# A change to a kernel

A Trainium2 kernel in Tile. Each change is traced through the code before it is run; then its result is given, and at the end why.

## The inputs

From the reference program:

~~~python
D_MODEL = 2048
BATCH = 1
SEQ = 256
DEPTH = 1
Q_BLOCK = 128
ROPE_THETA = 10000.0
NORM_EPS = 1e-6
MLA_HEADS = 8
MLA_NOPE_DIM = 128
MLA_ROPE_DIM = 64
MLA_V_DIM = 128
MLA_Q_LORA = 512
MLA_KV_LORA = 256
MLA_OUT = MLA_HEADS * MLA_V_DIM
DIFF_HEADS = 4
DIFF_HEAD_DIM = 128
DIFF_V_DIM = 2 * DIFF_HEAD_DIM
DIFF_W = DIFF_HEADS * 2 * DIFF_HEAD_DIM
DIFF_OUT = DIFF_HEADS * DIFF_V_DIM
MIX_WIDTH = MLA_OUT + DIFF_OUT
IN_SPLITS = (MLA_Q_LORA, MLA_KV_LORA, MLA_ROPE_DIM, DIFF_W, DIFF_W, DIFF_W)
IN_WIDTH = sum(IN_SPLITS)
MEM_TOKENS = 256
X_HEADS = 4
X_HEAD_DIM = 128
X_WIDTH = X_HEADS * X_HEAD_DIM
FFN_HIDDEN = int(math.ceil(8 * D_MODEL / 3 / 256) * 256)
kernel_name = "hybrid_mla_diffattn_parallel_heads_encoder"
_drawn_inputs = setup_inputs
def setup_inputs(seed: int = 0) -> dict:
    key = jax.random.key(seed)
    ks = iter(jax.random.split(key, 40))
    def dense(shape):
        return jax.random.normal(next(ks), shape, jnp.float32) * (shape[-2] ** -0.5)
    def gain(n):
        return 1.0 + 0.02 * jax.random.normal(next(ks), (DEPTH, n), jnp.float32)
    x = jax.random.normal(next(ks), (BATCH, SEQ, D_MODEL), jnp.float32)
    mem = jax.random.normal(next(ks), (BATCH, MEM_TOKENS, D_MODEL), jnp.float32)
    offsets = jax.random.randint(next(ks), (BATCH, 1), 0, 1024, dtype=jnp.int32)
    positions = jnp.arange(SEQ, dtype=jnp.int32)[None, :] + offsets
    return {
        "x": x,
        "mem": mem,
        "positions": positions,
        "g_mix": gain(D_MODEL),
        "w_in": dense((DEPTH, D_MODEL, IN_WIDTH)),
        "g_q_lat": gain(MLA_Q_LORA),
        "w_uq": dense((DEPTH, MLA_Q_LORA, MLA_HEADS * (MLA_NOPE_DIM + MLA_ROPE_DIM))),
        "g_kv_lat": gain(MLA_KV_LORA),
        "w_ukv": dense((DEPTH, MLA_KV_LORA, MLA_HEADS * (MLA_NOPE_DIM + MLA_V_DIM))),
        "lambda_q1": 0.1 * jax.random.normal(next(ks), (DEPTH, DIFF_HEAD_DIM), jnp.float32),
        "lambda_k1": 0.1 * jax.random.normal(next(ks), (DEPTH, DIFF_HEAD_DIM), jnp.float32),
        "lambda_q2": 0.1 * jax.random.normal(next(ks), (DEPTH, DIFF_HEAD_DIM), jnp.float32),
        "lambda_k2": 0.1 * jax.random.normal(next(ks), (DEPTH, DIFF_HEAD_DIM), jnp.float32),
        "g_diff_sub": gain(DIFF_V_DIM),
        "w_out": dense((DEPTH, MIX_WIDTH, D_MODEL)),
        "g_xattn": gain(D_MODEL),
        "g_mem": gain(D_MODEL),
        "w_xq": dense((DEPTH, D_MODEL, X_WIDTH)),
        "w_xk": dense((DEPTH, D_MODEL, X_WIDTH)),
        "w_xv": dense((DEPTH, D_MODEL, X_WIDTH)),
        "w_xo": dense((DEPTH, X_WIDTH, D_MODEL)),
        "g_ffn": gain(D_MODEL),
        "w_gate": dense((DEPTH, D_MODEL, FFN_HIDDEN)),
        "w_up": dense((DEPTH, D_MODEL, FFN_HIDDEN)),
        "w_down": dense((DEPTH, FFN_HIDDEN, D_MODEL)),
        "g_final": 1.0 + 0.02 * jax.random.normal(next(ks), (D_MODEL,), jnp.float32),
    }
def setup_inputs(seed=0):
    import zlib
    import numpy as np
    out = dict(_drawn_inputs(seed))
    spreads = {}
    factors = {'g_mix': 2.87,
     'g_q_lat': 8.0,
     'g_kv_lat': 8.0,
     'lambda_q1': 2.891,
     'g_diff_sub': 4.916,
     'g_xattn': 8.0,
     'g_mem': 8.0,
     'g_ffn': 4.186,
     'g_final': 2.716}
    for name, (base, spread) in spreads.items():
        noise = np.random.default_rng([zlib.crc32(name.encode()), seed]).standard_normal(out[name].shape)
        drawn = base * np.exp(spread * noise) if base else spread * noise
        out[name] = __import__('jax').numpy.asarray(drawn.astype(out[name].dtype))
    for name, factor in factors.items():
        out[name] = (out[name] * factor).astype(out[name].dtype)
    return out
~~~

## The kernel

This version passes the check below. Parts that the changes do not touch are left out, as marked.

~~~python
import math
from contextlib import ExitStack
import numpy as np
import concourse.bass as bass
import concourse.tile as tile
from concourse import mybir
from concourse.masks import make_identity
from concourse._compat import with_exitstack
F32 = mybir.dt.float32
F32R = mybir.dt.float32r
BF16 = mybir.dt.bfloat16
I32 = mybir.dt.int32
AF = mybir.ActivationFunctionType
ALU = mybir.AluOpType
AX = mybir.AxisListType
P = 128
S = 256
NT = S // P
D = 2048
KT = D // P
NH = 8
DN = 128
DR = 64
QL = 512
KVL = 256
DH = 4
DD = 128
DV = 256
XH = 4
XD = 128
FF = 5632
NFC = FF // 512
NPC = (FF - 512) // 1024
GU_KINDS = "PPWPWPWP"
G_ORDER, U_ORDER = (0, 1, 2, 3, 4, 5, 6, 7), (0, 2, 1, 4, 3, 6, 5, 7)
OUT_KINDS, OUT_ORDERS = ("PPPPWWPP", "PPPPWWWP"), ((0, 1, 2, 3, 4, 6, 5, 7), (0, 1, 2, 4, 3, 5, 7, 6))
DN_KINDS = "PP" + "PPWW" + ("PPWW" + "PPPW") * (NPC // 2)
DN_LAST = DN_KINDS[:-8] + "P" * 8
PLAIN, SUMS = ((0, 0), (0, 1), (1, 0), (1, 1)), ((0, 1), (0, 0), (1, 1), (1, 0))
EPS = 1e-6
LAMBDA_INIT = 0.8 - 0.6 * math.exp(-0.3 * 0)
RMAGIC = 12582912.0
class Split:
    def __init__(self, h, l):
        self.h, self.l = h, l
    def __getitem__(self, idx):
        return Split(self.h[idx], self.l[idx])
def turn_constants(n=5):
    from fractions import Fraction
    pi = Fraction(314159265358979323846264338327950288419716939937510582097494459, 10**62)
    left = 1 / (2 * pi)
    parts = []
    for _ in range(n):
        e = math.floor(math.log2(abs(float(left))))
        q = Fraction(2) ** (e - 11)
        v = round(left / q) * q
        parts.append(float(v))
        left -= v
    return parts
@with_exitstack
def encoder_block(ctx: ExitStack, tc: tile.TileContext, a, out):
    nc = tc.nc
    PS = bass.MemoryType.PSUM
    const = ctx.enter_context(tc.tile_pool(name="const", bufs=1))
    wp = ctx.enter_context(tc.tile_pool(name="wp", bufs=3))
    act = ctx.enter_context(tc.tile_pool(name="act", bufs=24))
    sb = ctx.enter_context(tc.tile_pool(name="sb", bufs=2))
    small = ctx.enter_context(tc.tile_pool(name="small", bufs=4))
    pacc = ctx.enter_context(tc.tile_pool(name="pacc", bufs=4, space=PS))
    pps = ctx.enter_context(tc.tile_pool(name="pps", bufs=4, space=PS))
    attention = ExitStack()
    early = attention.enter_context(tc.tile_pool(name="early", bufs=1))
    tables = ExitStack()
    tp = tables.enter_context(tc.tile_pool(name="tp", bufs=1))
    def mm(o, l, r, start, stop):
        nc.tensor.matmul(o, l.h, r.h, start=start, stop=False)
        nc.tensor.matmul(o, l.h, r.l, start=False, stop=False)
        nc.tensor.matmul(o, l.l, r.h, start=False, stop=stop)
    last_split, last_cast = [None], [None]
    def split_into(dst, src, scale=None, by_vector=False):
        if scale is None:
            last_cast[0] = nc.scalar.copy(out=dst.h, in_=src).ins
            last_split[0] = nc.vector.tensor_tensor(out=dst.l, in0=src, in1=dst.h.bitcast(F32), op=ALU.subtract).ins
        else:
            if by_vector:
                nc.vector.tensor_scalar(out=dst.h, in0=src, scalar1=scale, scalar2=None, op0=ALU.mult)
            else:
                nc.scalar.activation(dst.h, src, AF.Copy, scale=scale)
            nc.vector.scalar_tensor_tensor(
                out=dst.l, in0=src, scalar=scale, in1=dst.h.bitcast(F32), op0=ALU.mult, op1=ALU.subtract
            )
    def act_tile(shape=(P, 4, S), name="act"):
        return Split(
            act.tile(list(shape), F32R, name=name + "_h", tag="act"),
            act.tile(list(shape), F32R, name=name + "_l", tag="act"),
        )
    def weights(src, fine=False, pool=None, before_k=None, cut=None, raw=None):
        nk, ncols = src.shape[1:]
        begun = raw is not None
        if not begun:
            raw = wp.tile([P, 2048], F32, name="wraw", tag="wraw", bufs=3)
        raw = raw[:, :nk * ncols].rearrange("p (k c) -> p k c", k=nk)
# ... lines 103 to 111 left out
        for k in range(0, nk, step):
# ... lines 113 to 115 left out
            else:
                w = [wp.tile([P, 1024], F32R, name=x, tag=x, bufs=4)[:, :n * ncols].rearrange("p (k c) -> p k c", k=n)
# ... lines 118 to 126 left out
        return ks
    def project(actT, pieces, before=None, fine=0):
        accs = [acc_tile() for _ in range(NT)]
        ncols = pieces[0].shape[2]
        nk = sum(src.shape[1] for src in pieces)
        kt = 0
        for i, src in enumerate(pieces):
            if before is not None:
                before(i)
            for w in weights(src, i < fine):
                x = actT(kt)
                for tt in range(NT):
                    mm(accs[tt][:, :ncols], x[tt] if isinstance(x, tuple) else x[:, tt * P:(tt + 1) * P], w,
                       start=kt == 0, stop=kt == nk - 1)
                kt += 1
        return accs
    nat_pool = [early, 7]
    def nat(name):
        pool, bufs = nat_pool
        return pool.tile([P, 512], F32, name=name, tag="nat", bufs=bufs)
    banks = [(pacc, "acc"), (pps, "ps")]
    def acc_tile(name="acc"):
        pool, tag = banks[0]
        return pool.tile([P, 512], F32, name=name, tag=tag)
    def ps_tile(name):
        pool, tag = banks[1]
        return pool.tile([P, 512], F32, name=name, tag=tag)
    def rstd_of(ms, eps, name):
        cols = ms.shape[-1]
        r = small.tile([P, cols], F32, name=name, tag=name, bufs=2)
        nc.vector.tensor_scalar(out=r, in0=ms, scalar1=eps, scalar2=None, op0=ALU.add)
        nc.gpsimd.tensor_tensor(out=r, in0=r, in1=mhalf[:, :cols], op=ALU.pow)
        return r
    def meansq(src, dst, cols, n):
        junk = sb.tile([P, 512], BF16, name="junk", tag="junk", bufs=1)
        nc.scalar.activation(junk[:, :cols], src, AF.Square, scale=n ** -0.5, accum_out=dst)
    sum_pool = []
    def pair_raw(src):
        raw = wp.tile([P, 2048], F32, name="wraw", tag="wraw", bufs=3)
        raw = raw.rearrange("p (b c) -> p b c", b=4)
        tc.keep_in_program_order(nc.sync.dma_start(out=raw, in_=src))
        return raw
    def w_tile(n=2, pool=None):
        pool, tags, bufs = (wp, ("wh", "wl"), 4) if pool is None else (pool, ("wh2", "wl2"), 1)
        return Split(*[pool.tile([P, 1024], F32R, name=x, tag=x, bufs=bufs)[:, :n * 512].rearrange(
            "p (b c) -> p b c", b=n) for x in tags])
    def split_blocks(src, pool=None):
        w = w_tile(src.shape[1], pool)
        split_into(w, src)
        return w
    class Pair:
        def __init__(self, plain=None, forms=None):
            self.plain, self.forms = plain, forms
        def at(self, k, tt):
            return self.plain[:, k, tt * P:(tt + 1) * P] if self.forms is None else self.forms[:, 2 * tt + k, :]
    def summed_pair(a0, a1, in_psum=False):
        f = act_tile((P, 8, P), name="forms")
        s = nat("sums").rearrange("p (n t) -> p n t", n=4)
        a21 = a1[:, 0, :]
        if in_psum:
            a21 = nat("a21")[:, :P]
            nc.scalar.copy(out=a21, in_=a1[:, 0, :])
        nc.vector.tensor_tensor(out=s[:, 0, :], in0=a21, in1=a1[:, 1, :], op=ALU.subtract)
        nc.vector.tensor_tensor(out=s[:, 1, :], in0=a0[:, 0, :], in1=s[:, 0, :], op=ALU.subtract)
        nc.vector.tensor_tensor(out=s[:, 2, :], in0=a0[:, 0, :], in1=a21, op=ALU.subtract)
        nc.vector.tensor_tensor(out=s[:, 3, :], in0=a0[:, 1, :], in1=s[:, 1, :], op=ALU.subtract)
        split_into(f[:, 0:2, :], a0)
        split_into(f[:, 2:4, :], a1)
        split_into(f[:, 4:8, :], s)
        return Pair(forms=f)
    def wide_project(pairs, src, order, kinds, leave, join, closed=(0, 1), before=None):
        accs = [[acc_tile() for _ in range(2)] for _ in range(NT)]
        used = [[False] * 2 for _ in range(NT)]
        summed = [i for i in order if kinds[i] == "W"]
        plain = [i for i in order if i not in summed]
        Q = {}
        for n, i in enumerate(order):
            stop = n == len(order) - 1
            if before is not None:
                before(n)
            raw = pair_raw(src[i])
            if i not in summed:
                w = [split_blocks(raw[:, 2 * k:2 * k + 2, :]) for k in range(2)]
                for tt in range(NT):
                    for oc in range(2):
                        for k in range(2):
                            ends = stop or i == plain[-1] and tt == oc == 1
                            mm(accs[tt][oc], pairs[i].at(k, tt), w[k][:, oc, :], not used[tt][oc],
                               ends and k == 1 and oc in closed)
                            used[tt][oc] = True
                continue
            if i == summed[0]:
                Q = {q: ps_tile(f"q{q}") for q in (1, 5, 7, 6)}
            b11 = split_blocks(raw[:, 1:3, :])
            if sum_pool:
                t = sum_pool[0].tile([P, 4, 512], F32, name="tsum", tag="tsum", bufs=1)
                nc.vector.tensor_tensor(out=t[:, 0:2, :], in0=raw[:, 1:3, :],
                                        in1=raw[:, 0:1, :].to_broadcast([P, 2, 512]), op=ALU.add)
                t13 = split_blocks(t[:, 0:2, :])
                b21 = split_blocks(raw[:, 3:4, :])
                nc.vector.tensor_tensor(out=t[:, 2, :], in0=t[:, 0, :], in1=raw[:, 2, :], op=ALU.add)
                nc.vector.tensor_tensor(out=t[:, 3, :], in0=t[:, 2, :], in1=raw[:, 3, :], op=ALU.add)
                t24 = split_blocks(t[:, 2:4, :], sum_pool[0])
            else:
                b21 = split_blocks(raw[:, 3:4, :])
                t = [soft.tile([P, 512], F32, name="tsum", tag="e", bufs=4) for _ in range(4)]
                t13, t24 = [], []
                for n, (x, y) in enumerate(((raw[:, 1, :], raw[:, 0, :]), (raw[:, 2, :], raw[:, 0, :]),
                                            (t[0], raw[:, 2, :]), (t[2], raw[:, 3, :]))):
                    nc.vector.tensor_tensor(out=t[n], in0=x, in1=y, op=ALU.add)
                    if n < 2:
                        w = Split(*[wp.tile([P, 1024], F32R, name=x, tag=x, bufs=4)[:, :512] for x in ("wh", "wl")])
                    else:
                        w = Split(*[soft.tile([P, 512], F32R, name=x, tag=x, bufs=2) for x in ("pT_h", "pT_l")])
                    split_into(w, t[n])
                    (t13 if n < 2 else t24).append(w)
            own = i == summed[0], i == summed[-1]
            t1, t3, t2, t4 = [t[:, j, :] for t in (t13, t24) for j in range(2)] if sum_pool else t13 + t24
            A11, A12, A21, A22, S5, S6, S7, S3 = [pairs[i].forms[:, n, :] for n in range(8)]
            mm(Q[1], A11, b11[:, 0, :], *own)
            mm(accs[0][1], S3, b11[:, 1, :], False, stop)
            mm(Q[5], S5, t1, *own)
            mm(Q[7], S7, t3, *own)
            mm(accs[0][0], A12, b21[:, 0, :], False, stop)
            mm(Q[6], S6, t2, *own)
            mm(accs[1][0], A22, t4, False, stop)
            if i == summed[-1]:
                leave(Q)
        for tt in range(NT):
            for oc in closed:
                join(tt, oc, accs[tt][oc])
        banks.reverse()
        return accs
    def wide_result(pairs, src, order, kinds):
        res = []
        def leave(Q):
            res[:] = [act.tile([P, 2, 512], F32, name=f"res{tt}", tag="act") for tt in range(NT)]
            q1, x, v, y = res[0][:, 0, :], res[0][:, 1, :], res[1][:, 0, :], res[1][:, 1, :]
            nc.scalar.copy(out=q1, in_=Q[1])
            nc.vector.tensor_tensor(out=v, in0=Q[6], in1=q1, op=ALU.subtract)
            nc.vector.tensor_tensor(out=x, in0=Q[5], in1=v, op=ALU.add)
            nc.vector.tensor_tensor(out=v, in0=v, in1=Q[7], op=ALU.subtract)
            nc.vector.tensor_tensor(out=y, in0=Q[5], in1=v, op=ALU.add)
        def join(tt, oc, acc):
            r = res[tt][:, oc, :]
            nc.vector.tensor_tensor(out=r, in0=acc, in1=r, op=ALU.subtract if (tt, oc) == (1, 0) else ALU.add)
        wide_project(pairs, src, order, kinds, leave, join)
        return res
    def wide_add(pairs, src, order, kinds, oc0, done=None, closed=(0, 1), before=None):
        def x(tt, oc):
            return x_res[tt][:, (oc0 + oc) * 512:(oc0 + oc + 1) * 512]
        def leave(Q):
            v, u = nat("v"), nat("u")
            nc.scalar.copy(out=u, in_=Q[1])
            nc.vector.tensor_tensor(out=v, in0=Q[6], in1=u, op=ALU.subtract)
            nc.vector.tensor_tensor(out=x(0, 0), in0=x(0, 0), in1=Q[1], op=ALU.add)
            nc.vector.tensor_tensor(out=u, in0=Q[5], in1=v, op=ALU.add)
            nc.vector.tensor_tensor(out=v, in0=v, in1=Q[7], op=ALU.subtract)
            nc.vector.tensor_tensor(out=x(1, 1), in0=x(1, 1), in1=Q[5], op=ALU.add)
            nc.vector.tensor_tensor(out=x(0, 1), in0=x(0, 1), in1=u, op=ALU.add)
            nc.vector.tensor_tensor(out=x(1, 0), in0=x(1, 0), in1=v, op=ALU.subtract)
            nc.vector.tensor_tensor(out=x(1, 1), in0=x(1, 1), in1=v, op=ALU.add)
        def join(tt, oc, acc):
            nc.vector.tensor_tensor(out=x(tt, oc), in0=x(tt, oc), in1=acc, op=ALU.add)
            if done is not None:
                done(tt, oc0 + oc)
        return wide_project(pairs, src, order, kinds, leave, join, closed, before)
    LAT = KVL + DR
    lat_raw = wp.tile([P, 2048], F32, name="wraw", tag="wraw", bufs=3)
# ... lines 296 to 299 left out
    first = small.tile([P, 25], F32, name="first", bufs=1)[:, :1]
    nc.scalar.copy(out=first, in_=warm[:, :1])
    warm = warm.bitcast(BF16)
    wps = pps.tile([P, 512], F32, name="wps", tag="ps")
    for n in [512] * 8 + [256] * 3:
        nc.tensor.matmul(wps[:, :n], warm[:, :P], warm[:, :n], start=True, stop=True)
    gains = const.tile([P, 74], F32, name="gains")
    g_mix, g_q, g_kv = gains[:, 0:16], gains[:, 16:20], gains[:, 20:22]
    g_x, g_m, g_f = gains[:, 22:38], gains[:, 38:54], gains[:, 54:70]
    NF = DR // 2 + DD // 2
    posi = early.tile([P, NT], I32, name="posi")
    invf = early.tile([P, NF], F32, name="invf")
    ident = const.tile([P, P], F32, name="ident")
    make_identity(nc, ident)
    mhalf = const.tile([P, 8], F32, name="mhalf")
    nc.gpsimd.memset(mhalf, -0.5)
    class Transposed:
        def __init__(self, src, g, name, first=None):
            self.src, self.g, self.name, self.pieces, self.first = src, g, name, [], first
        def load(self, i, k=0, n=4):
            if k == 0:
                self.pieces.append(act_tile(name=self.name))
            t = self.pieces[i]
            raw = act.tile([P, 4, S], F32, name="xraw", tag="act")
            tc.keep_in_program_order(nc.sync.dma_start(out=raw[:, :n, :], in_=self.src[i, :, k:k + n, :]))
            if i == k == 0 and self.first is not None:
                self.first()
            for j in range(n):
                kt = 4 * i + k + j
                split_into(t[:, k + j, :], raw[:, j, :], self.g[:, kt:kt + 1], self.first is not None and kt == 0)
        def load_one(self, kt):
            self.load(kt // 4, kt % 4, 1)
        def __call__(self, kt):
            return self.pieces[kt // 4][:, kt % 4, :]
    x_res = [const.tile([P, D], F32, name=f"xres{tt}") for tt in range(NT)]
    xss = small.tile([P, NT, 4], F32, name="xss", tag="xss", bufs=1)
# ... lines 336 to 340 left out
    for i in range(8):
# ... lines 342 to 350 left out
        for k, w in enumerate(weights(a["w_in_lat"][i], one_by_one,
                                      before_k=lambda k: one_by_one and x0T.load_one(2 * i + k),
                                      cut=QL if i == 0 else None, raw=lat_raw if i == 0 else None)):
            xk = x0T(2 * i + k)
            for tt in range(NT):
                x = xk[:, tt * P:(tt + 1) * P]
                mm(acc_q[tt], x, w[:, :QL], i + k == 0, i == 7 and k == 1)
                mm(acc_kv[tt][:, :LAT], x, w[:, QL:], i + k == 0, i == 7 and k == 1)
    posf = early.tile([P, NT], F32, name="posf")
    nc.gpsimd.tensor_copy(out=posf, in_=posi)
    ang = tp.tile([P, NT, NF], F32, name="ang")
    for tt in range(NT):
        nc.gpsimd.tensor_scalar(out=ang[:, tt, :], in0=invf, scalar1=posf[:, tt:tt + 1], scalar2=None, op0=ALU.mult)
    a1r = tp.tile([P, NT, NF], F32R, name="a1r")
    nc.gpsimd.tensor_copy(out=a1r, in_=ang)
    a1 = a1r.bitcast(F32)
    a2 = tp.tile([P, NT, NF], F32, name="a2")
    nc.gpsimd.tensor_tensor(out=a2, in0=ang, in1=a1, op=ALU.subtract)
    turns = tp.tile([P, NT, NF], F32, name="turns")
    prod = tp.tile([P, NT, NF], F32, name="prod")
    def less_whole(dst, src):
        nc.gpsimd.tensor_scalar(out=ang, in0=src, scalar1=RMAGIC, scalar2=-RMAGIC, op0=ALU.add, op1=ALU.add)
        nc.gpsimd.tensor_tensor(out=dst, in0=src, in1=ang, op=ALU.subtract)
    cs = turn_constants()
    terms = [(a1, cs[4]), (a2, cs[3]), (a1, cs[3]), (a2, cs[2]), (a1, cs[2]), (a2, cs[1]), (a1, cs[1]), (a2, cs[0]),
             (a1, cs[0])]
    for n, (part, c) in enumerate(terms):
        dst = turns if n == 0 else prod
        nc.gpsimd.tensor_scalar(out=dst, in0=part, scalar1=c, scalar2=None, op0=ALU.mult)
        if n >= 4:
            less_whole(prod, prod)
        if n:
            nc.gpsimd.tensor_tensor(out=turns, in0=turns, in1=prod, op=ALU.add)
    less_whole(turns, turns)
    nc.gpsimd.tensor_scalar(out=prod, in0=turns, scalar1=0.25, scalar2=None, op0=ALU.add)
    less_whole(prod, prod)
    def rope(dst, src, c_t, s_t, heads, half):
        n = heads * 2 * half
        sv = src.rearrange("p (g t f) -> p g t f", g=heads, t=2)
        dv = dst.rearrange("p (g t f) -> p g t f", g=heads, t=2)
        tmp = nat("ropetmp")
        tv = tmp[:, :n].rearrange("p (g t f) -> p g t f", g=heads, t=2)
        for h in range(2):
            nc.vector.tensor_tensor(out=tv[:, :, h, :], in0=sv[:, :, 1 - h, :],
                                    in1=s_t[:, h, :].unsqueeze(1).to_broadcast([P, heads, half]), op=ALU.mult)
            nc.vector.tensor_tensor(out=dv[:, :, h, :], in0=sv[:, :, h, :],
                                    in1=c_t[:, h, :].unsqueeze(1).to_broadcast([P, heads, half]), op=ALU.mult)
        nc.vector.tensor_tensor(out=dst, in0=dst, in1=tmp[:, :n], op=ALU.add)
    def transposed(dst, src, tt, n, gain=None, raw=None):
        pt = ps_tile("pt")
        for j in range(n):
            nc.tensor.transpose(out=pt[:, j * P:(j + 1) * P], in_=src[:, j * P:(j + 1) * P], identity=ident)
        pv = pt[:, :n * P].rearrange("p (j t) -> p j t", t=P)
        if gain is not None:
            g = nat("gT").rearrange("p (j t) -> p j t", t=P) if raw is None else raw[:, :, tt * P:(tt + 1) * P]
            nc.vector.tensor_tensor(out=g[:, :n, :], in0=pv, in1=gain.unsqueeze(2).to_broadcast([P, n, P]),
                                    op=ALU.mult)
            pv = g[:, :n, :]
        split_into(dst[:, :n, tt * P:(tt + 1) * P], pv)
    def rms_rows(c, src, tt, width, n, name):
        nc.vector.tensor_scalar(out=c[:, :width], in0=src[:, :width], scalar1=rstd1[:, tt:tt + 1], scalar2=None,
                                op0=ALU.mult)
        ss = small.tile([P, 1], F32, name="ss", tag="ss")
        meansq(c[:, :n], ss, n, n)
        r = rstd_of(ss, EPS, name)
        nc.vector.tensor_scalar(out=c[:, :n], in0=c[:, :n], scalar1=r, scalar2=None, op0=ALU.mult)
    def diff_project(half, which):
        return project(x0T, [w_in[2 * which + half, i] for i in range(4)])
    cqT = act_tile(name="cqT")
    lat = act_tile(name="lat")
    ckvT, krT = lat[:, 0:2, :], lat[:, 2:4, :]
    for tt in range(NT):
        for c in range(4):
            meansq(x_res[tt][:, c * 512:(c + 1) * 512], xss[:, tt, c:c + 1], 512, D)
    xs1 = small.tile([P, NT], F32, name="xs1", tag="xs1", bufs=1)
    nc.vector.reduce_sum(out=xs1, in_=xss, axis=AX.X)
    rstd1 = rstd_of(xs1, EPS, "rstd1")
    two_pi = float(np.nextafter(np.float32(2 * math.pi), np.float32(0)))
    cosr = early.tile([P, NT, 2, DR // 2], F32, name="cosr")
    sinr = early.tile([P, NT, 2, DR // 2], F32, name="sinr")
    cosd = early.tile([P, NT, 2, DD // 2], F32, name="cosd")
    sind = early.tile([P, NT, 2, DD // 2], F32, name="sind")
    def latents_normalized():
        cqs = [nat("cq") for _ in range(NT)]
        for tt in range(NT):
            rms_rows(cqs[tt], acc_q[tt], tt, QL, QL, "rq")
        with tc.issue_after(last_cast[0]):
            for c_t, s_t, f0, f1 in ((cosr, sinr, 0, DR // 2), (cosd, sind, DR // 2, NF)):
                for h in range(2):
                    nc.scalar.activation(s_t[:, :, h, :], turns[:, :, f0:f1], AF.Sin, scale=two_pi if h else -two_pi)
                    nc.scalar.activation(c_t[:, :, h, :], prod[:, :, f0:f1], AF.Sin, scale=two_pi)
        for t in (cosd, sind):
            for tt in range(NT):
                nc.gpsimd.tensor_scalar(out=t[:, tt], in0=t[:, tt], scalar1=rstd1[:, tt:tt + 1], scalar2=None,
                                        op0=ALU.mult)
        ckvs = [nat("ckv") for _ in range(NT)]
        for tt in range(NT):
            rms_rows(ckvs[tt], acc_kv[tt], tt, KVL + DR, KVL, "rkv")
        for tt in range(NT):
            transposed(cqT, cqs[tt], tt, 4, g_q)
        for tt in range(NT):
# ... lines 452 to 461 left out
    soft = soft_pool.enter_context(tc.tile_pool(name="soft", bufs=2))
    soft.tile([P, 16], F32, name="gap", bufs=1)
    def diff_rope(acc):
        t = act_tile(name="dT")
        for tt in range(NT):
            n = nat("dn")
            rope(n, acc[tt], cosd[:, tt], sind[:, tt], 4, 64)
            transposed(t, n, tt, 4)
        return t
    def values(accs, r=None, n=512):
        t = act_tile((P, NT, 512), name="val")
        for tt in range(NT):
            split_into(t[:, tt, :n], accs[tt][:, :n], None if r is None else r[:, tt:tt + 1])
        return t
    def stationary(wk, xT, nk, name):
        t = act_tile(name=name)
        for hp in range(2):
            ps = ps_tile(name)
            for j in range(2):
                h = hp * 2 + j
                for kt in range(nk):
                    mm(ps[:, j * S:(j + 1) * S], wk[kt][:, h * P:(h + 1) * P], xT[:, kt, :],
                       kt == 0, kt == nk - 1)
            split_into(t[:, 2 * hp:2 * hp + 2, :], ps.rearrange("p (j t) -> p j t", j=2))
        return t
# ... lines 487 to 489 left out
    for tt in range(NT):
# ... lines 491 to 494 left out
    for hg in range(2):
# ... lines 496 to 499 left out
        kT.append(stationary(weights(a["w_ukv_k"][hg]), ckvT, 2, "kT"))
        vv.append(values(project(lambda kt: ckvT[:, kt, :], [a["w_ukv_v"][hg]])))
    mla_split = last_split[0]
    def scores(qs, ks):
        ps = ps_tile("psc")
        for tt in range(NT):
            for n, (q, k) in enumerate(zip(qs, ks)):
                mm(ps[:, tt * S:(tt + 1) * S], q[:, tt * P:(tt + 1) * P], k, n == 0, n == len(qs) - 1)
        return ps.rearrange("p (t k) -> p t k", t=NT)
    def softmax_parts(ps, scale):
        nm = small.tile([P, NT], F32, name="nm", tag="nm", bufs=4)
        nc.vector.tensor_reduce(out=nm, in_=ps, axis=AX.X, op=ALU.max, negate=True)
        nc.vector.tensor_scalar(out=nm, in0=nm, scalar1=scale, scalar2=None, op0=ALU.mult)
        e = soft.tile([P, NT, S], F32, name="e", tag="e", bufs=4)
        ssum = small.tile([P, NT], F32, name="ssum", tag="ssum", bufs=4)
        for tt in range(NT):
            nc.scalar.activation(e[:, tt, :], ps[:, tt, :], AF.Exp, bias=nm[:, tt:tt + 1], scale=scale,
                                 accum_out=ssum[:, tt:tt + 1])
        r = small.tile([P, NT], F32, name="rs", tag="rs", bufs=4)
        nc.vector.reciprocal(out=r, in_=ssum)
        return e, r
    def prob_T(p, t=None):
        pt = ps_tile("ppt")
        for kt in range(NT):
            for tt in range(NT):
                nc.tensor.transpose(out=pt[:, kt * S + tt * P:kt * S + (tt + 1) * P],
                                    in_=p[:, tt, kt * P:(kt + 1) * P], identity=ident)
        if t is None:
            t = Split(soft.tile([P, NT, S], F32R, name="pT_h", tag="pT_h", bufs=2),
                      soft.tile([P, NT, S], F32R, name="pT_l", tag="pT_l", bufs=2))
        split_into(t, pt.rearrange("p (k q) -> p k q", k=NT))
        return t
    def softmax(ps, scale):
        e, r = softmax_parts(ps, scale)
        for tt in range(NT):
            nc.vector.tensor_scalar(out=e[:, tt, :], in0=e[:, tt, :], scalar1=r[:, tt:tt + 1], scalar2=None,
                                    op0=ALU.mult)
        return e
    def heads_out(dst, pTs, v, h):
        po = ps_tile("po")
        for j in range(2):
            for kt in range(NT):
                mm(po[:, j * S:(j + 1) * S], v[:, kt, (h + j) * P:(h + j + 1) * P], pTs[j][:, kt, :],
                   kt == 0, kt == NT - 1)
        split_into(dst, po.rearrange("p (j t) -> p j t", j=2))
    mixT = []
    for hg in range(2):
        t = act_tile(name="mixT")
        mixT.append(t)
        for hp in range(2):
            ps = [scores([qT[hg][:, h, :], qrT[:, 2 * hg + hp, :]], [kT[hg][:, h, :], krT[:, h % 2, :]])
                  for h in (2 * hp, 2 * hp + 1)]
            pTs = [prob_T(softmax(s, (DN + DR) ** -0.5)) for s in ps]
            heads_out(t[:, 2 * hp:2 * hp + 2, :], pTs, vv[hg], 2 * hp)
    lamv = nat("lamv").rearrange("p (n f) -> p n f", n=4)
    tc.keep_in_program_order(nc.sync.dma_start(out=lamv, in_=a["lam"].partition_broadcast(P)))
    nc.gpsimd.tensor_tensor(out=lamv[:, 0::2, :], in0=lamv[:, 0::2, :], in1=lamv[:, 1::2, :], op=ALU.mult)
    ldot = const.tile([P, 2], F32, name="ldot")
    nc.vector.reduce_sum(out=ldot, in_=lamv[:, 0::2, :], axis=AX.X)
    lexp = const.tile([P, 2], F32, name="lexp")
    nc.scalar.activation(lexp, ldot, AF.Exp)
    neg_lam = const.tile([P, 1], F32, name="neg_lam")
    nc.vector.scalar_tensor_tensor(out=neg_lam, in0=lexp[:, 1:2], scalar=-LAMBDA_INIT, in1=lexp[:, 0:1],
                                   op0=ALU.add, op1=ALU.subtract)
    gdb = early.tile([P, DV], F32, name="gdb")
    tc.keep_in_program_order(nc.sync.dma_start(out=gdb, in_=a["g_diff_sub"].partition_broadcast(P)))
    nc.gpsimd.tensor_scalar(out=gdb, in0=gdb, scalar1=1.0 - LAMBDA_INIT, scalar2=None, op0=ALU.mult)
    def diff_probs(dq, dk):
        probs = []
        for hh in range(2):
            (e1, r1), (e2, r2) = [
                softmax_parts(scores([dq[:, 2 * hh + c, :]], [dk[:, 2 * hh + c, :]]), DD ** -0.5) for c in range(2)]
            nr2 = small.tile([P, NT], F32, name="nr2", tag="nr2")
            nc.vector.tensor_scalar(out=nr2, in0=r2, scalar1=neg_lam, scalar2=None, op0=ALU.mult)
            for tt in range(NT):
                nc.vector.tensor_scalar(out=e1[:, tt, :], in0=e1[:, tt, :], scalar1=r1[:, tt:tt + 1], scalar2=None,
                                        op0=ALU.mult)
                nc.vector.scalar_tensor_tensor(out=e1[:, tt, :], in0=e2[:, tt, :], scalar=nr2[:, tt:tt + 1],
                                               in1=e1[:, tt, :], op0=ALU.mult, op1=ALU.add)
            probs.append(e1)
        return probs
    def diff_heads(probs, dv, kinds):
        plain = act_tile(name="diffT") if "P" in kinds else None
        pTs = [prob_T(p) for p in probs]
        pos = [ps_tile("pod") for _ in range(2)]
        for hh in range(2):
            for tt in range(NT):
                for kt in range(NT):
                    mm(pos[hh][:, tt * DV:(tt + 1) * DV], pTs[hh][:, kt, tt * P:(tt + 1) * P],
                       dv[:, kt, hh * DV:(hh + 1) * DV], kt == 0, kt == NT - 1)
        ons = []
        for po in pos:
            ss = small.tile([P, NT], F32, name="ssd", tag="ssd")
            for tt in range(NT):
                meansq(po[:, tt * DV:(tt + 1) * DV], ss[:, tt:tt + 1], DV, DV)
            r = rstd_of(ss, 1e-5, "rd")
            on = nat("on")
            for tt in range(NT):
                nc.vector.scalar_tensor_tensor(out=on[:, tt * DV:(tt + 1) * DV], in0=po[:, tt * DV:(tt + 1) * DV],
                                               scalar=r[:, tt:tt + 1], in1=gdb, op0=ALU.mult, op1=ALU.mult)
            ons.append(on)
        pairs = []
        for hh, on in enumerate(ons):
            pt = ps_tile("pdt")
            for e in range(2):
                for tt in range(NT):
                    nc.tensor.transpose(out=pt[:, e * S + tt * P:e * S + (tt + 1) * P],
                                        in_=on[:, tt * DV + e * P:tt * DV + (e + 1) * P], identity=ident)
            pt = pt.rearrange("p (e t) -> p e t", e=2)
            if kinds[hh] == "W":
                pairs.append(summed_pair(pt[:, :, :P], pt[:, :, P:], True))
            else:
                m = plain[:, 2 * hh:2 * hh + 2, :]
                split_into(m, pt)
                pairs.append(Pair(m))
        return pairs
    def add_out(accs, oc):
        for tt in range(NT):
            xs = x_res[tt][:, oc * 512:(oc + 1) * 512]
            nc.vector.tensor_tensor(out=xs, in0=xs, in1=accs[tt], op=ALU.add)
    with tc.issue_after(mla_split):
        dq0 = diff_rope(acc_dq)
    dk0 = diff_rope(diff_project(0, 1))
    dv0 = values(diff_project(0, 2), rstd1)
    probs = diff_probs(dq0, dk0)
    diff = diff_heads(probs, dv0, OUT_KINDS[1][4:6])
    dq1 = diff_rope(diff_project(1, 0))
    dk1 = diff_rope(diff_project(1, 1))
    probs = diff_probs(dq1, dk1)
    dv1 = values(diff_project(1, 2), rstd1)
    diff += diff_heads(probs, dv1, OUT_KINDS[1][6:])
    def column_T(t, oc, tt, gain, ssq, raw=None):
        xs = x_res[tt][:, oc * 512:(oc + 1) * 512]
        transposed(t, xs, tt, 4, gain[:, 4 * oc:4 * oc + 4], raw)
        meansq(xs, ssq[:, tt, oc:oc + 1], 512, D)
    def rstd_of_sums(ssq, name):
        s1 = small.tile([P, NT], F32, name=name + "s1", tag=name + "s1", bufs=1)
        nc.vector.reduce_sum(out=s1, in_=ssq, axis=AX.X)
        return rstd_of(s1, EPS, name + "r")
    mix = [Pair(t[:, k:k + 2, :]) for t in mixT for k in (0, 2)] + diff
    mT = Transposed(a["memT"], g_m, "mT")
    x1p = []
    x1ss = small.tile([P, NT, 4], F32, name="x1ss", tag="x1ss", bufs=1)
    late = [(0, 6), (0, 7), (1, 1)]
    for h in range(2):
        wide_add(mix, a["w_out"][h], OUT_ORDERS[h], OUT_KINDS[h], 2 * h,
                 before=lambda n: (h, n) in late and mT.load(late.index((h, n))))
    def x1_column(oc):
        x1p.append(act_tile(name="x1T"))
        for tt in range(NT):
            column_T(x1p[oc], oc, tt, g_x, x1ss)
    def x1T(kt):
        return x1p[kt // 4][:, kt % 4, :]
    acc = project(mT, [a["w_xk"][i] for i in range(4)], before=lambda i: x1_column(i - 1) if i else mT.load(3))
    x1_column(3)
    rstdx = rstd_of_sums(x1ss, "x1T")
    mss = small.tile([P, NT, 4], F32, name="mss", tag="mss", bufs=1)
    for tt in range(NT):
        for c in range(2):
            mn = act.tile([P, 1024], F32, name="mn", tag="act")
# ... lines 660 to 662 left out
    ms1 = small.tile([P, NT], F32, name="ms1", tag="ms1", bufs=1)
    nc.vector.reduce_sum(out=ms1, in_=mss, axis=AX.X)
    rstdm = rstd_of(ms1, EPS, "rstdm")
    xkT = act_tile(name="xkT")
    for tt in range(NT):
        n = nat("xk")
        nc.vector.tensor_scalar(out=n, in0=acc[tt], scalar1=rstdm[:, tt:tt + 1], scalar2=None, op0=ALU.mult)
        transposed(xkT, n, tt, 4)
    acc = project(x1T, [a["w_xq"][i] for i in range(4)])
    xqT = act_tile(name="xqT")
    for tt in range(NT):
        n = nat("xq")
        nc.vector.tensor_scalar(out=n, in0=acc[tt], scalar1=rstdx[:, tt:tt + 1], scalar2=None, op0=ALU.mult)
        transposed(xqT, n, tt, 4)
    pxT = [act_tile(name="pxT") for _ in range(2)]
    ps = [scores([xqT[:, h, :]], [xkT[:, h, :]]) for h in range(XH)]
    for h in range(XH):
        prob_T(softmax(ps[h], XD ** -0.5), pxT[h // 2][:, h % 2 * 2:h % 2 * 2 + 2, :])
    xv = values(project(mT, [a["w_xv"][i] for i in range(4)]), rstdm)
    xoT = act_tile(name="xoT")
    for half in range(2):
        heads_out(xoT[:, 2 * half:2 * half + 2, :], [pxT[half][:, 0:2, :], pxT[half][:, 2:4, :]], xv, 2 * half)
    x2raw, x2p = [], []
    x2ss = small.tile([P, NT, 4], F32, name="x2ss", tag="x2ss", bufs=1)
    for oc in range(4):
        accs = project(lambda kt: xoT[:, kt, :], [a["w_xo"][oc, 0]])
        x2p.append(act_tile(name="x2T"))
        x2raw.append(act.tile([P, 4, S], F32, name="x2T_f", tag="act"))
        for tt in range(NT):
            xs = x_res[tt][:, oc * 512:(oc + 1) * 512]
            nc.vector.tensor_tensor(out=xs, in0=xs, in1=accs[tt], op=ALU.add)
            column_T(x2p[oc], oc, tt, g_f, x2ss, x2raw[oc])
    rstdf = rstd_of_sums(x2ss, "x2T")
    def x2T(kt):
        return x2p[kt // 4][:, kt % 4, :]
    soft_pool.close()
    attention.close()
    wsum = ctx.enter_context(tc.tile_pool(name="wsum", bufs=1))
    sum_pool.append(wsum)
    nat_pool[:] = wsum, 5
    def normalized_pairs():
        rb = nat("rb")
        rps = ps_tile("rps")
        for tt in range(NT):
            nc.vector.tensor_copy(out=rb[:, tt * P:(tt + 1) * P], in_=rstdf[:, tt:tt + 1].to_broadcast([P, P]))
            nc.tensor.transpose(out=rps[:, tt * P:(tt + 1) * P], in_=rb[:, tt * P:(tt + 1) * P], identity=ident)
        rrow = nat("rrow")
        nc.scalar.copy(out=rrow[:, :S], in_=rps[:, :S])
        for xr in x2raw:
            nc.vector.tensor_tensor(out=xr, in0=xr, in1=rrow[:, :S].unsqueeze(1).to_broadcast([P, 4, S]), op=ALU.mult)
        pairs = []
        t, n = None, 4
        for i, kind in enumerate(GU_KINDS):
            xr = x2raw[i // 2][:, i % 2 * 2:i % 2 * 2 + 2, :]
            if kind == "P":
                if n == 4 and "P" in GU_KINDS[i + 1:]:
                    t, n = act_tile(name="x2n"), 0
                elif n == 4:
                    t = Split(*[wsum.tile([P, 2, S], F32R, name="odd" + x, tag="odd" + x, bufs=1) for x in "hl"])
                    n = 0
                split_into(t[:, n:n + 2, :], xr)
                pairs.append(Pair(t[:, n:n + 2, :]))
                n += 2
            else:
                pairs.append(summed_pair(xr[:, :, :P], xr[:, :, P:]))
        return pairs
    def narrow_chunk(c):
        ga = project(x2T, [a["w_gate0"][0, i] for i in range(4)])
        xn = normalized_pairs()
        ua = project(x2T, [a["w_up0"][0, i] for i in range(4)])
        t = act_tile(name="hT")
        for tt in range(NT):
            r = rstdf[:, tt:tt + 1]
            sg = nat("sg")
            nc.scalar.activation(sg, ga[tt], AF.Silu, scale=r)
            h = nat("h")
            nc.vector.scalar_tensor_tensor(out=h, in0=ua[tt], scalar=r, in1=sg, op0=ALU.mult, op1=ALU.mult)
            transposed(t, h, tt, 4)
        return [Pair(t[:, 0:2, :]), Pair(t[:, 2:4, :])], xn
    def wide_chunk(c, kinds):
        g = wide_result(xn, a["w_gate"][c], G_ORDER, GU_KINDS)
        for tt in range(NT):
# ... lines 745 to 749 left out
        if kinds[2] == "P":
            spare = Split(*[wsum.tile([P, 2, S], F32R, name="hT2" + x, tag="hT2" + x, bufs=1) for x in "hl"])
        pts = []
        for oc in range(2):
# ... lines 754 to 769 left out
    fss = small.tile([P, NT, 7], F32, name="fss", tag="fss", bufs=1)
# ... lines 771 to 773 left out
    for gi, (chunks, order) in enumerate(groups):
# ... lines 775 to 779 left out
        src = [a["w_dn"][h, pair0:pair0 + len(hp)] for h in range(2)]
# ... lines 781 to 786 left out
        gfb = [act.tile([P, 1024], F32, name="gfb", tag="act") for _ in range(2)]
        for c in range(2):
            nc.gpsimd.dma_start(out=gfb[c], in_=a["g_final"][:, c * 1024:(c + 1) * 1024].partition_broadcast(P))
        def final_square(tt, oc):
            meansq(x_res[tt][:, oc * 512:(oc + 1) * 512], fss[:, tt, oc:oc + 1], 512, D)
        def final_gain(tt, oc):
            xs = x_res[tt][:, oc * 512:(oc + 1) * 512]
            nc.vector.tensor_tensor(out=xs, in0=xs, in1=gfb[oc // 2][:, oc % 2 * 512:(oc % 2 + 1) * 512], op=ALU.mult)
        def xT(kt):
            return tuple(hp[kt // 2].at(kt % 2, tt) for tt in range(NT))
        wide_add(hp, src[0], order, kinds, 0, final_square)
        accs = wide_add(hp, src[1], (0, 1, 2, 3, 4), DN_LAST[-8:], 2, closed=(1,))
        summed_up = last_split[0]
        kts = [2 * i + k for i in (5, 6, 7) for k in range(2)]
        kt = 0
# ... lines 802 to 810 left out
        add_out([accs[tt][0] for tt in range(NT)], 2)
        for tt in range(NT):
# ... lines 813 to 816 left out
        oc = 3
        for tt in range(NT):
# ... lines 819 to 827 left out
            rf = small.tile([P, 1], F32, name="rf", tag="rf")
# ... lines 829 to 835 left out
            nc.vector.scalar_tensor_tensor(out=xr[:, 1536:], in0=xr[:, 1536:], scalar=rf, in1=gfb[1][:, 512:],
                                           op0=ALU.mult, op1=ALU.mult)
            nc.vector.tensor_scalar(out=xr[:, 1280:1536], in0=xr[:, 1280:1536], scalar1=rf, scalar2=None,
                                    op0=ALU.mult)
            nc.sync.dma_start(out=orow[:, 1280:], in_=xr[:, 1280:])
def _pieces(w, ncols=512, nk=4):
    k, n = w.shape
    return w.reshape(k // (nk * P), nk, P, n // ncols, ncols).transpose(3, 0, 2, 1, 4)
def _pairs(w, order):
    k, n = w.shape
    b = w.reshape(k // 256, 2, P, n // 1024, 2, 512).transpose(3, 0, 2, 1, 4, 5)
    return np.stack([np.stack([b[:, i, :, r, c] for r, c in (SUMS if kind == "W" else PLAIN)], axis=2)
                     for i, kind in enumerate(order)], axis=1)
def _by_partition(v):
    return v.reshape(-1, P).T
def _lay_out(i):
# ... lines 852 to 861 left out
    arrays = {
# ... lines 863 to 867 left out
        "invf": invf[None],
        "gains": gains,
        "lam": lam[None],
        "g_diff_sub": i["g_diff_sub"],
        "g_final": i["g_final"][None],
        "w_in": _pieces(w_in[:, QL + KVL + DR:]),
        "w_in_lat": _pieces(w_in[:, :QL + KVL + DR], QL + KVL + DR, 2)[0],
        "w_uq_r": _pieces(uq[:, :, DN:].reshape(QL, -1))[0, 0],
        "w_uq_n": _pieces(uq[:, :, :DN].reshape(QL, -1))[:, 0],
        "w_ukv_k": _pieces(ukv[:, :, :DN].reshape(KVL, -1), nk=2)[:, 0],
        "w_ukv_v": _pieces(ukv[:, :, DN:].reshape(KVL, -1), nk=2)[:, 0],
        "w_out": np.concatenate([_pairs(i["w_out"][0][:, 1024 * h:1024 * h + 1024], OUT_KINDS[h]) for h in range(2)]),
        "w_xq": _pieces(i["w_xq"][0])[0],
        "w_xk": _pieces(i["w_xk"][0])[0],
        "w_xv": _pieces(i["w_xv"][0])[0],
        "w_xo": _pieces(i["w_xo"][0]),
        "w_gate0": _pieces(i["w_gate"][0][:, :512]),
        "w_up0": _pieces(i["w_up"][0][:, :512]),
        "w_gate": _pairs(i["w_gate"][0][:, 512:], GU_KINDS),
        "w_up": _pairs(i["w_up"][0][:, 512:], GU_KINDS),
        "w_dn": np.concatenate([_pairs(i["w_down"][0][:, :1024], DN_KINDS), _pairs(i["w_down"][0][:, 1024:], DN_LAST)]),
        "w_down": _pieces(i["w_down"][0][-768:, 1024:], nk=2),
    }
    return {k: np.ascontiguousarray(v) for k, v in arrays.items()}
def kernel(**inputs):
    import concourse.bacc as _bacc
    from concourse.bass_utils import run_bass_kernel_spmd as _run
    nc = _bacc.Bacc("TRN2", target_bir_lowering=False, num_devices=1)
    arrays = _lay_out({k: np.asarray(v) for k, v in inputs.items()})
    aps = {
        n: nc.dram_tensor(f"in_{n}", v.shape, mybir.dt.from_np(v.dtype), kind="ExternalInput").ap()
        for n, v in arrays.items()
    }
    out = nc.dram_tensor("out_0", (S, D), F32, kind="ExternalOutput").ap()
    with tile.TileContext(nc, schedule_with_timeline_sim=True) as tc:
        encoder_block(tc, aps, out)
    r = _run(nc, [{f"in_{n}": v for n, v in arrays.items()}], core_ids=[0])
    return r.results[0]["out_0"].reshape(1, S, D)
~~~

## The check

Each version is built for the chip and then run in the instruction-level simulator with its race detector on. The run must end, and the outputs must be finite and agree with the reference within bounds. A version can fail by a data race, a semaphore race, a deadlock, NaN or inf, wrong values, a read of memory that it has not written, or a refusal by the build. The simulator fills memory that was never written with NaN and refuses most reads of bytes that still belong to an earlier tile. Tile gives a tile its slot at its first write; tiles of one tag take their slots in the order in which the code first writes them, while other ready work may be reordered; a deadlock over slots is found when the kernel is built. The race detector takes semaphore waits and drains, with what follows from them, as order. Queue order serves between TensorE's matmuls and transposes, except in the row-tile case below; on another engine it does not order a compute instruction's write after an earlier compute instruction's read, whatever the distance. It also counts as data races, when nothing orders them, two engines on one PSUM bank and 32-partition quadrant, reads included; two matmuls from different row tiles of one tiling mode into one bank and quadrant; and two Pool instructions in which different Q7 cores both read or both write the same 16 partitions, the cores being counted from each operand's start partition. A wait on an engine's compute instruction covers its earlier compute instructions. Most reads of SBUF or PSUM bytes last written under another tensor's name are refused, padding included.

## Change 1, to the kernel above

~~~diff
--- before.py
+++ after.py
@@ -34,6 +34,7 @@
 GU_KINDS = "PPWPWPWP"
 G_ORDER, U_ORDER = (0, 1, 2, 3, 4, 5, 6, 7), (0, 2, 1, 4, 3, 6, 5, 7)
 OUT_KINDS, OUT_ORDERS = ("PPPPWWPP", "PPPPWWWP"), ((0, 1, 2, 3, 4, 6, 5, 7), (0, 1, 2, 4, 3, 5, 7, 6))
+XO_KINDS = "PW"
 DN_KINDS = "PP" + "PPWW" + ("PPWW" + "PPPW") * (NPC // 2)
 DN_LAST = DN_KINDS[:-8] + "P" * 8
 PLAIN, SUMS = ((0, 0), (0, 1), (1, 0), (1, 1)), ((0, 1), (0, 0), (1, 1), (1, 0))
@@ -396,15 +397,19 @@
             nc.vector.tensor_tensor(out=dv[:, :, h, :], in0=sv[:, :, h, :],
                                     in1=c_t[:, h, :].unsqueeze(1).to_broadcast([P, heads, half]), op=ALU.mult)
         nc.vector.tensor_tensor(out=dst, in0=dst, in1=tmp[:, :n], op=ALU.add)
-    def transposed(dst, src, tt, n, gain=None, raw=None):
+    def transposed(dst, src, tt, n, gain=None, raw=None, by_scalar=False):
         pt = ps_tile("pt")
         for j in range(n):
             nc.tensor.transpose(out=pt[:, j * P:(j + 1) * P], in_=src[:, j * P:(j + 1) * P], identity=ident)
         pv = pt[:, :n * P].rearrange("p (j t) -> p j t", t=P)
         if gain is not None:
             g = nat("gT").rearrange("p (j t) -> p j t", t=P) if raw is None else raw[:, :, tt * P:(tt + 1) * P]
-            nc.vector.tensor_tensor(out=g[:, :n, :], in0=pv, in1=gain.unsqueeze(2).to_broadcast([P, n, P]),
-                                    op=ALU.mult)
+            if by_scalar:
+                for j in range(n):
+                    nc.scalar.activation(g[:, j, :], pv[:, j, :], AF.Copy, scale=gain[:, j:j + 1])
+            else:
+                nc.vector.tensor_tensor(out=g[:, :n, :], in0=pv, in1=gain.unsqueeze(2).to_broadcast([P, n, P]),
+                                        op=ALU.mult)
             pv = g[:, :n, :]
         split_into(dst[:, :n, tt * P:(tt + 1) * P], pv)
     def rms_rows(c, src, tt, width, n, name):
@@ -541,7 +546,11 @@
             for kt in range(NT):
                 mm(po[:, j * S:(j + 1) * S], v[:, kt, (h + j) * P:(h + j + 1) * P], pTs[j][:, kt, :],
                    kt == 0, kt == NT - 1)
-        split_into(dst, po.rearrange("p (j t) -> p j t", j=2))
+        po = po.rearrange("p (j t) -> p j t", j=2)
+        if dst is None:
+            return summed_pair(po[:, :, :P], po[:, :, P:], True)
+        split_into(dst, po)
+        return Pair(dst)
     mixT = []
     for hg in range(2):
         t = act_tile(name="mixT")
@@ -630,7 +639,7 @@
     diff += diff_heads(probs, dv1, OUT_KINDS[1][6:])
     def column_T(t, oc, tt, gain, ssq, raw=None):
         xs = x_res[tt][:, oc * 512:(oc + 1) * 512]
-        transposed(t, xs, tt, 4, gain[:, 4 * oc:4 * oc + 4], raw)
+        transposed(t, xs, tt, 4, gain[:, 4 * oc:4 * oc + 4], raw, raw is not None)
         meansq(xs, ssq[:, tt, oc:oc + 1], 512, D)
     def rstd_of_sums(ssq, name):
         s1 = small.tile([P, NT], F32, name=name + "s1", tag=name + "s1", bufs=1)
@@ -679,18 +688,18 @@
     for h in range(XH):
         prob_T(softmax(ps[h], XD ** -0.5), pxT[h // 2][:, h % 2 * 2:h % 2 * 2 + 2, :])
     xv = values(project(mT, [a["w_xv"][i] for i in range(4)]), rstdm)
-    xoT = act_tile(name="xoT")
-    for half in range(2):
-        heads_out(xoT[:, 2 * half:2 * half + 2, :], [pxT[half][:, 0:2, :], pxT[half][:, 2:4, :]], xv, 2 * half)
+    xoT = act_tile(name="xoT")[:, 0:2, :]
+    xo = [heads_out([xoT, None][half], [pxT[half][:, 0:2, :], pxT[half][:, 2:4, :]], xv, 2 * half)
+          for half in range(2)]
     x2raw, x2p = [], []
     x2ss = small.tile([P, NT, 4], F32, name="x2ss", tag="x2ss", bufs=1)
+    wide_add(xo, a["w_xo2"], (1, 0), XO_KINDS, 0)
     for oc in range(4):
-        accs = project(lambda kt: xoT[:, kt, :], [a["w_xo"][oc, 0]])
+        if oc >= 2:
+            add_out(project(lambda kt: tuple(xo[kt // 2].at(kt % 2, tt) for tt in range(NT)), [a["w_xo"][oc - 2, 0]]), oc)
         x2p.append(act_tile(name="x2T"))
         x2raw.append(act.tile([P, 4, S], F32, name="x2T_f", tag="act"))
         for tt in range(NT):
-            xs = x_res[tt][:, oc * 512:(oc + 1) * 512]
-            nc.vector.tensor_tensor(out=xs, in0=xs, in1=accs[tt], op=ALU.add)
             column_T(x2p[oc], oc, tt, g_f, x2ss, x2raw[oc])
     rstdf = rstd_of_sums(x2ss, "x2T")
     def x2T(kt):
@@ -880,7 +889,8 @@
         "w_xq": _pieces(i["w_xq"][0])[0],
         "w_xk": _pieces(i["w_xk"][0])[0],
         "w_xv": _pieces(i["w_xv"][0])[0],
-        "w_xo": _pieces(i["w_xo"][0]),
+        "w_xo2": _pairs(i["w_xo"][0][:, :1024], XO_KINDS)[0],
+        "w_xo": _pieces(i["w_xo"][0][:, 1024:]),
         "w_gate0": _pieces(i["w_gate"][0][:, :512]),
         "w_up0": _pieces(i["w_up"][0][:, :512]),
         "w_gate": _pairs(i["w_gate"][0][:, 512:], GU_KINDS),
~~~

### Trace

1. The diff, hunk by hunk.
 - `XO_KINDS = "PW"`: a new string, pair 0 plain and pair 1 summed.
 - `transposed`: a flag `by_scalar`. The gain multiply becomes four ScalarE activations from bank `pt` into `g[:, j, :]`.
 - `heads_out`: with `dst is None` it returns `summed_pair(..., True)`, otherwise `Pair(dst)`. This touches tag `act` (forms) and tag `nat` (sums, a21).
 - `column_T`: passes `raw is not None` as the flag.
 - Cross attention: `xoT` is cut to `[:, 0:2, :]`, `xo` is a list of two pairs, and `wide_add(xo, a["w_xo2"], (1, 0), XO_KINDS, 0)` covers output columns 0 to 1023. `project` plus `add_out` cover columns 1024 to 2047.
 - `_lay_out`: `w_xo2` through `_pairs`, `w_xo` cut to the last 1024 columns.

2. ScalarE gain. `nc.scalar.activation(g[:, j, :], pv[:, j, :], AF.Copy, scale=gain[:, j:j + 1])` reads 128 fp32 columns of PSUM and writes SBUF; the scale is a [P, 1] operand. `gain` is `gain[:, 4 * oc:4 * oc + 4]` of `g_f`, 16 columns, so for oc=3 it spans 12 to 15. The Trainium skill's ScalarE page states that scale may be a per-partition pointer operand and that PSUM operands are allowed. For tt=1, `raw[:, :, 128:256]` is [P, 4, 128], and j runs over 0 to 3. All four slices are written before `split_into` reads `g[:, :n, :]`. Legal and complete.

3. `column_T` with `raw=None` (the `x1_column` calls) passes False, so that path is unchanged.

4. `heads_out` callers. For `mixT`, `dst` is given and the returned Pair is dropped. For xo, half 0 writes `xoT` [P, 2, 256]; half 1 gets None. `po[:, :, :P]` is a0 with dims (k, t), and `po[:, :, P:]` is a1. `summed_pair` with `in_psum=True` copies `a1[:, 0, :]` to SBUF first, so each VectorE op has only one PSUM input: `a21` minus PSUM, PSUM minus `s`, PSUM minus `a21`, PSUM minus `s`. That is the way `diff_heads` calls it. Its operands hold up.

5. Tokens in `Pair.at`. With forms, `2 * tt + k` picks 0, 1 for tt=0 (a0) and 2, 3 for tt=1 (a1). For `project`, kt=0,1 uses `xo[0]`, kt=2,3 uses `xo[1]`; each call returns a tuple of two, which `isinstance(x, tuple)` accepts. Shapes agree.

6. Weight arrays. `w_xo[0]` is [512, 2048]; the first 1024 columns through `_pairs` give one column block, and `[0]` leaves [2, 128, 4, 512]. `src[1]` is [128, 4, 512], which `pair_raw` accepts. `_pieces` of the other half gives [2, 1, 128, 4, 512], and `[oc - 2, 0]` for oc=2, 3 uses 0 and 1. Pair 1 is laid out by SUMS, pair 0 by PLAIN, which matches the kinds. `_lay_out` is partly left out, but these entries are printed.

7. Space and slots. `sum_pool` is still empty here, so the summed branch takes `soft`, which closes only after `rstdf`. The tags `e`, `pT_h`, `pT_l`, `wh`, `wl` all exist. On `act`, live at the end of the block: forms 2, xoT 2, x2T 8, x2T_f 4, with pxT 4 and xv 2 possibly not yet released; 22 of 24. No slot cycle shows.

8. PSUM parity. Two `w_out` calls reverse `banks` twice, so at this call `acc_tile` uses `pacc` and `ps_tile` uses `pps`. accs take 4 of 4, Q takes 4 of 4. After the call `banks.reverse()` swaps roles; the helpers pick by `banks[0]` and `banks[1]`, so later calls follow.

9. Question: does order (1, 0) suit `wide_project`? By hand: `kinds[1] == "W"`, so `summed = [1]`, `plain = [0]`, and `used` is all False.
 First trip, n=0, i=1, stop = (0 == 1) = False. It enters the summed branch; Q is allocated as i == summed[0]. `own` is (True, True). The Q groups for 1, 5, 7, 6 each start and stop inside this trip: fine. The inner `for n, (x, y)` reuses n, but `stop` is already computed and the outer enumerate resets n.
 Three accumulations then go straight into accs:
 `mm(accs[0][1], S3, b11[:, 1, :], False, stop)`,
 `mm(accs[0][0], A12, b21[:, 0, :], False, stop)`,
 `mm(accs[1][0], A22, t4, False, stop)`.
 All three carry start=False, and these are the first writes into those three tiles. Nothing in this branch sets `used`.

10. What those matmuls do. By the Trainium skill's PSUM page, a matmul without `first_mm` adds where the written bit is set and overwrites where it is clear, and bits persist. The `pacc` banks were last used by accumulators such as those of `project(mT, [a["w_xv"]...])`, whose matmuls set the bits of all 512 columns. So these add onto a previous tile's sums.

11. Last trip, n=1, i=0, stop=True, plain branch. For each (tt, oc) with k=0: `mm(accs[tt][oc], pairs[i].at(k, tt), w[k][:, oc, :], not used[tt][oc], ...)` has start = not False = True. The first of the three matmuls clears the bank's bits and overwrites all 512 columns. So whatever trip 0 left in `accs[0][0]`, `accs[0][1]` and `accs[1][0]`, stale or not, is erased. Could the plain matmuls go first instead? Both write the same tile, so Tile keeps their traced order on TensorE; the overwrite comes last on every schedule.

12. Size of the loss. `accs[0][0]` lacks A12·B21, `accs[0][1]` lacks S3·B12 and `accs[1][0]` lacks A22·t4. `leave` still adds the Q combinations to `x_res`, and these need the missing products to form the full block product. The sums t and S forms are of the order of the data, so three of the four blocks of columns 0 to 1023 are wrong by a term as large as the cross-attention contribution itself, which then runs through the FFN. Nothing restores it: `join` simply adds the accumulators.

13. Do passing calls meet this? G_ORDER, U_ORDER, both OUT_ORDERS and the printed (0, 1, 2, 3, 4) start with pair 0, and GU_KINDS, both OUT_KINDS and `DN_LAST[-8:]` have "P" there. So `used` became True for all four accumulators before any summed pair. Only the new order begins with a summed one. The down-projection orders in `groups` are left out and do not bear on this call.

14. Could another result come first? Step 10's add touches bytes of an earlier tile, so a simulator that counts accumulation as a read would refuse there. The written-bit behaviour otherwise yields finite stale data, which step 11 overwrites, so no NaN follows. No unordered pair was found: the new ScalarE reads of `pt` and the VectorE reads of `po` go through Tile's dependencies.

15. Weighing. The certain fault on every schedule is the lost summed products of pair 1, overwritten by the start=True matmuls of pair 0. The refusal of the stale accumulate is possible but depends on whether accumulation counts as a read of another tile's bytes. The forecast is finite output that disagrees with the reference; a refused read is the second choice.

Verdict before the run: it gives wrong values (chance of passing: 3 in 100).

### Result

The version read memory that it had not written, or went out of bounds.

~~~text
RuntimeError: Attempt to read data for psum tensor acc_4112 (id: 133) accessed memory that's potentially conflicting with
  - acc_3659 (line 151, id: 116)
~~~

## Trying a fix

Steps 9, 10 and 14 found it: acc_4112 (id 133) is likely a wide_add accumulator whose first matmul, with start=False, touches bytes of acc_3659 (line 151, id 116). Plain pair 0 must come first. Other printed orders already do so; forcing a start in the summed branch would leave step 11's overwrite.

~~~diff
--- before.py
+++ after.py
@@ -694,5 +694,5 @@
     x2raw, x2p = [], []
     x2ss = small.tile([P, NT, 4], F32, name="x2ss", tag="x2ss", bufs=1)
-    wide_add(xo, a["w_xo2"], (1, 0), XO_KINDS, 0)
+    wide_add(xo, a["w_xo2"], (0, 1), XO_KINDS, 0)
     for oc in range(4):
         if oc >= 2:
~~~

Pair 0 opens all four accumulators with start=True and closes accs[1][1]; pair 1 then adds its three products and closes the others. Q still opens and closes within one trip, and the weight layout goes by kind, not order. The risks left are a slot cycle over act or nat in printed or left-out lines, the single bank reversal that the later code now inherits, and rounding in the sums. The same helpers pass in the w_out calls, so a pass is likely. Chance of passing: 86 in 100.

The patched version passed the check.

The run confirms that, with plain pair 0 first, no read is refused, the build finds no slot cycle and the outputs stay within bounds; the patched version was not run on a chip. The patch cures the fault and gives up only the summed-first order. `wide_project` itself still relies on a plain pair first. Its summed branch could take `not used[tt][oc]` as start and then set `used`.

## Why change 1 failed

The rule is the check's: most reads of bytes last written under another tensor's name are refused. The message shows that a PSUM accumulate onto set written bits counts as such a read. Before the change, printed orders beginning with a "P" pair protected these lines through `not used[tt][oc]`. A chip would be harmed: by the Trainium skill's PSUM page, the plain pair's `first_mm` loses three products without an error.

The trace in hindsight. Steps 9 and 10 reached the right lines. Steps 14 and 15 then ranked the refusal second because it "depends on whether accumulation counts as a read of another tile's bytes", and left that open. Adding to old contents has to read them, and step 10 had already established the set bits. The refusal falls in trip 0, before the overwrite of trip 1 and before any output is compared, so it is met first on every schedule.

Steps 11 and 12 are sound as a second fault, the erased products, though no run reached it. Step 12 misnames one factor: `b11[:, 1, :]` is `raw[:, 2, :]`, which `SUMS` makes block (1, 1), so the lost product is S3·B22 and not S3·B12; the count of three stands. The patched version does not have this fault, since the plain pair comes first and pair 1 adds to it.

To carry over. When a change reorders the pieces of an accumulation, find the first matmul into each new PSUM tile and check that it starts the group; check also that no later matmul starts the group again. If the first one has `start=False` on a reused bank whose bits are set, and nothing else has written the new tile, it reads the earlier tile, and the simulator refuses that before any wrong value is compared.
